# A change to a kernel

A Trainium2 kernel in raw Bass. Each change is traced through the code before it is run; then its result is given, and at the end why.

## The inputs

From the reference program:

~~~python
D_MODEL = 2048
BATCH = 1
SEQ = 512
DEPTH = 1
DEC_BATCH = 8
DEC_SEQ = 1
PAST_LEN = 1024
PAGE_SIZE = 128
MIX_WIDTH = D_MODEL
C_CONV = MIX_WIDTH // 2
N_HEADS = 8
HEAD_DIM = (MIX_WIDTH - C_CONV) // N_HEADS
ATTN_W = N_HEADS * HEAD_DIM
CONV_W = 31
N_IDX_HEADS = 16
D_IDX = 64
TOPK_MAX = 256
D_FF = 4 * D_MODEL
ROPE_THETA = 10000.0
EPS = 1e-6
Q_BLOCK = 128
IN_SPLITS = (C_CONV, 2 * C_CONV, 2 * C_CONV + ATTN_W, 2 * C_CONV + 2 * ATTN_W,
             2 * C_CONV + 3 * ATTN_W, 2 * C_CONV + 3 * ATTN_W + N_IDX_HEADS * D_IDX,
             2 * C_CONV + 3 * ATTN_W + N_IDX_HEADS * D_IDX + D_IDX)
D_IN = 2 * C_CONV + 3 * ATTN_W + N_IDX_HEADS * D_IDX + D_IDX + N_IDX_HEADS
kernel_name = 'hymba_conformer_dsa_step'
F32 = jnp.float32
_drawn_inputs = setup_inputs
def setup_inputs(seed: int = 0) -> dict:
    key = jax.random.key(seed)
    ks = iter(jax.random.split(key, 32))
    def nrm(shape, scale):
        return jax.random.normal(next(ks), shape, F32) * scale
    n_pages = PAST_LEN // PAGE_SIZE
    n_used = DEC_BATCH * n_pages
    n_pool = n_used + n_used // 4
    x_prompt = nrm((BATCH, SEQ, D_MODEL), 1.0)
    x_sample = nrm((DEC_BATCH, DEC_SEQ, D_MODEL), 1.0)
    cache_k = nrm((DEPTH, n_pool, PAGE_SIZE, N_HEADS, HEAD_DIM), 1.0)
    cache_v = nrm((DEPTH, n_pool, PAGE_SIZE, N_HEADS, HEAD_DIM), 1.0)
    cache_kidx = nrm((DEPTH, n_pool, PAGE_SIZE, D_IDX), 1.0)
    state_conv = nrm((DEPTH, DEC_BATCH, CONV_W - 1, C_CONV), 0.5)
    page_table = jax.random.permutation(next(ks), n_pool)[:n_used].reshape(DEC_BATCH, n_pages).astype(jnp.int32)
    c_prompt = nrm((BATCH, D_MODEL), 1.0)
    c_sample = nrm((DEC_BATCH, D_MODEL), 1.0)
    return {
        'x_prompt': x_prompt,
        'x_sample': x_sample,
        'cache_k': cache_k,
        'cache_v': cache_v,
        'cache_kidx': cache_kidx,
        'state_conv': state_conv,
        'page_table': page_table,
        'c_prompt': c_prompt,
        'c_sample': c_sample,
        'norm1_g': 1.0 + nrm((DEPTH, D_MODEL), 0.02),
        'w_ada': nrm((DEPTH, D_MODEL, 6 * D_MODEL), D_MODEL ** -0.5),
        'b_ada': nrm((DEPTH, 6 * D_MODEL), 0.02),
        'w_in': nrm((DEPTH, D_MODEL, D_IN), D_MODEL ** -0.5),
        'conv_w': nrm((DEPTH, CONV_W, C_CONV), CONV_W ** -0.5),
        'conv_b': nrm((DEPTH, C_CONV), 0.02),
        'conv_ln_g': 1.0 + nrm((DEPTH, C_CONV), 0.02),
        'conv_ln_b': nrm((DEPTH, C_CONV), 0.02),
        'w_out': nrm((DEPTH, MIX_WIDTH, D_MODEL), MIX_WIDTH ** -0.5),
        'norm2_g': 1.0 + nrm((DEPTH, D_MODEL), 0.02),
        'w_ff1': nrm((DEPTH, D_MODEL, D_FF), D_MODEL ** -0.5),
        'w_ff2': nrm((DEPTH, D_FF, D_MODEL), D_FF ** -0.5),
        'final_g': 1.0 + nrm((D_MODEL,), 0.02),
    }
def setup_inputs(seed=0):
    import zlib
    import numpy as np
    out = dict(_drawn_inputs(seed))
    spreads = {}
    factors = {'norm1_g': 2.83,
     'conv_b': 5.823,
     'conv_ln_g': 22.468,
     'conv_ln_b': 57.193,
     'norm2_g': 9.889,
     'final_g': 21.907}
    for name, (base, spread) in spreads.items():
        noise = np.random.default_rng([zlib.crc32(name.encode()), seed]).standard_normal(out[name].shape)
        drawn = base * np.exp(spread * noise) if base else spread * noise
        out[name] = __import__('jax').numpy.asarray(drawn.astype(out[name].dtype))
    for name, factor in factors.items():
        out[name] = (out[name] * factor).astype(out[name].dtype)
    return out
~~~

## The kernel

This version passes the check below. Parts that the changes do not touch are left out, as marked.

~~~python
import concourse.bass as bass
from concourse import mybir
F32 = mybir.dt.float32
F32R = mybir.dt.float32r
U32 = mybir.dt.uint32
I32 = mybir.dt.int32
ACT = mybir.ActivationFunctionType
ALU = mybir.AluOpType
AX = mybir.AxisListType.X
ds = bass.ds
P = 128
D = 2048
KT = D // P
NP = 512
NS = 8
N = NP + NS
NH = N // 2
QT = NP // P
# ... lines 19 to 21 left out
HI = 16
DI = 64
# ... lines 24 to 43 left out
T_QI, T_MISC, T_Q, T_K, T_V, T_CONV, T_OUT, T_FF = 0, 8, 9, 17, 25, 33, 49, 65
# ... lines 45 to 49 left out
MISC_SKIP = P - DI - HI
# ... lines 51 to 53 left out
def build(nc, a, o):
    def at(name, shape, dt, offset):
        return nc.alloc_sbuf_tensor_at(name, shape, dt, offset=offset)
# ... lines 57 to 61 left out
    def region(start):
        here = [start]
        def put(name, shape, dt=F32):
            t = at(name, shape, dt, here[0])
# ... lines 66 to 72 left out
    a_hi = keep("a_hi", [P, KT, N], F32R)
    a_lo = keep("a_lo", [P, KT, N], F32R)
# ... lines 75 to 86 left out
    X = keep.here[0]
# ... lines 88 to 90 left out
    ada_lo = at("ada_lo", [P, 2, 4 * 512], F32R, X)
    vrow = r0("vrow", [P, P])
    brow = r0("brow", [P, P])
    assert r0.here[0] <= act_at + 2 * 33280
    xtok = at("xtok", [P, 2, D], F32, X)
    s0 = region(X + 2 * 16640)
    xrow = s0("xrow", [NS, D])
    crow = s0("crow", [9, D])
    assert s0.here[0] <= X + 3 * 16640, s0.here
    kpair = at("kpair", [P, NS // 2, 2, 4, 2, DI], F32, w_at)
    kraw = at("kraw", [P, NS // 2, 2, 2, 4 * DI], F32, w_at + 16384)
    kisT = at("kisT", [P, NS // 2, PAST], F32, X + 16640)
    XT = X + 3 * 16640
    sx = region(XT)
    xT = sx("xT", [P, KT, N])
    stat = region(sx.here[0])
    rstd = stat("rstd", [P, N])
    sq = stat("sq", [P, 2, N])
    cwrow = at("cwrow", [W, C], F32, stat.here[0])
    t1 = stat("t1", [P, 2, N])
    prow = at("prow", [1, NS * PAGES], I32, stat.here[0])
    hs = stat("hs", [P, KT, NS])
    arow = stat("arow", [18, 512])
    csil = at("csil", [9, D], F32, XT)
    m0 = region(X)
# ... lines 116 to 122 stand in the diff
    rows = m0("rows", [P, 2, NS], U32)
    smask = m0("smask", [P, 2, NS])
    snew = m0("snew", [H, NS])
    m8 = m0("m8", [P, 4, 8])
    sm = at("sm", [H, TOPS + 1], F32, m0.here[0])
    sidx = m0("sidx", [NS, TOPS + 8])
    pq = m0("pq", [P, HI, NS])
    e0 = region(m0.here[0])
    iu = at("iu", [NS, 2, TOPS], U32, e0.here[0])
# ... lines 132 to 142 stand in the diff
    wisel = e0("wisel", [HI, NS, NS])
    qis = e0("qis", [DI, HI, NS])
    qisb = e0("qisb", [P, 2, HI])
    wib = e0("wib", [HI, NS])
    caus = e0("caus", [P, P])
    onehot = e0("onehot", [HI, NS, NS])
    ptab = e0("ptab", [NS, PAGES], I32)
    ptf = e0("ptf", [NS, PAGES])
    i8 = e0("i8", [NS, 2, 8], U32)
    wis8 = e0("wis8", [NS, HI])
    nw = e0("nw", [NS, HI * NS])
    l0 = region(m0.here[0])
    kg = l0("kg", [P, 2, C])
    vg = l0("vg", [P, 2, C])
    vh = l0("vh", [P, QT, P])
    pr = l0("pr", [P, 1280])
    qh = l0("qh", [P, N])
    qsb = l0("qsb", [P, H])
    u = l0("u", [P, W - 1 + NP])
    us = l0("us", [P, NS, W])
    ua = l0("ua", [P, N])
    sg = l0("sg", [P, N])
    ust = at("ust", [P, NS, W], F32, l0.here[0])
    acc = l0("acc", [P, 2, NP])
# ... lines 167 to 177 left out
    adl = at("adl", [P, 2, 4 * 512], F32, X + 16640)
    adl_hi = at("adl_hi", [P, 2, 4 * 512], F32R, X)
    adl_lo = at("adl_lo", [P, 2, 4 * 512], F32R, X + 2 * 16640)
    b_hi = at("b_hi", [P, FB, N], F32R, X)
    b_lo = at("b_lo", [P, FB, N], F32R, X + 16640)
    tl = region(act_at)
    grow = tl("grow", [P, D])
    yrow = tl("yrow", [P, 2, D])
    fsq = tl("fsq", [P, D])
    fstat = tl("fstat", [P, 5, 8])
    ps = nc.alloc_psum_tensor("ps", [P, 8, 512], F32)
    xspill = nc.dram_tensor("xspill", [P, KT * N], F32).ap()
    def sem(name):
        return nc.alloc_semaphore(name)
    raw_landed = [sem(f"raw_landed{i}") for i in range(RAW)]
    ada_landed = [sem(f"ada_landed{i}") for i in range(4)]
    adl_landed = [sem("adl_landed0"), sem("adl_landed1")]
    hi_done, lo_done, split_used = sem("hi_done"), sem("lo_done"), sem("split_used")
    acc_done = sem("acc_done")
    free_dve, free_act = sem("free_dve"), sem("free_act")
    c_in, vec_in, ident_in, const_in, pt_in, xs_in = (
        sem("c_in"), sem("vec_in"), sem("ident_in"), sem("const_in"), sem("pt_in"), sem("xs_in"))
    x_in = [sem("x_in0"), sem("x_in1")]
    ones_set, silu_sig, silu_done = sem("ones_set"), sem("silu_sig"), sem("silu_done")
    c_tr, c_ready, vec_tr, vec_ready = sem("c_tr"), sem("c_ready"), sem("vec_tr"), sem("vec_ready")
    x_tr, x_copied_dve, x_copied_act = sem("x_tr"), sem("x_copied_dve"), sem("x_copied_act")
    ada_hi_done, ada_lo_done, ada_used, ada_row, ada_tr, mod_done = (
        sem("ada_hi_done"), sem("ada_lo_done"), sem("ada_used"), sem("ada_row"), sem("ada_tr"), sem("mod_done"))
    sq_done, sq_summed, var_mm, var_done, std_done, rstd_done = (
# ... lines 207 to 213 stand in the diff
        sem("qis_set"), sem("pq_done"), sem("nw_mm"), sem("nw_done"), sem("kraw_in"))
    kid_tr, kis_act, kis_dve, qisb_set, sdots, srelu, ssum, sadd = (
        sem("kid_tr"), sem("kis_act"), sem("kis_dve"), sem("qisb_set"), sem("sdots"), sem("srelu"), sem("ssum"), sem("sadd"))
    k_copied, kv_tr, kv_staged = sem("k_copied"), sem("kv_tr"), sem("kv_staged")
    kv_stored = [sem("kv_stored0"), sem("kv_stored1")]
    idx_ready, idx_tr, rows_ready, snew_ready = sem("idx_ready"), sem("idx_tr"), sem("rows_ready"), sem("snew_ready")
    qh_set, s_mm, p_max, p_exp, p_inv, p_ready, p_tr, pT_ready, pv_mm, pv_out = (
        sem("qh_set"), sem("s_mm"), sem("p_max"), sem("p_exp"), sem("p_inv"), sem("p_ready"), sem("p_tr"),
        sem("pT_ready"), sem("pv_mm"), sem("pv_out"))
    vh_in, st_in, kg_in, vg_in, ridx_set = sem("vh_in"), sem("st_in"), sem("kg_in"), sem("vg_in"), sem("ridx_set")
    qsb_set, qb_mm, km_done, sT_tr, s_max, s_exp, s_ready, sp_tr, pTs_ready, pvs_mm, pvs_out = (
        sem("qsb_set"), sem("qb_mm"), sem("km_done"), sem("sT_tr"), sem("s_max"), sem("s_exp"), sem("s_ready"),
        sem("sp_tr"), sem("pTs_ready"), sem("pvs_mm"), sem("pvs_out"))
    u_ready, u_staged, us_stated, u_stored, state_out = (
        sem("u_ready"), sem("u_staged"), sem("us_stated"), sem("u_stored"), sem("state_out"))
    u_zero, conv_done = sem("u_zero"), sem("conv_done")
    mu_mm, csub, cnorm, csig_done, mix_done, mhi, mlo = (
        sem("mu_mm"), sem("csub"), sem("cnorm"), sem("csig_done"), sem("mix_done"), sem("mhi"), sem("mlo"))
    qlo, kpair_ready = sem("qlo"), sem("kpair_ready")
    x_updated, hb_done, bhi, blo = sem("x_updated"), sem("hb_done"), sem("bhi"), sem("blo")
    g_in, f_tr, f_sum, f_var, f_std, f_y = (
        sem("g_in"), sem("f_tr"), sem("f_sum"), sem("f_var"), sem("f_std"), sem("f_y"))
    y_stored = [sem("y_stored0"), sem("y_stored1")]
    def loop(eng, n, body, first=1, last=0):
        for i in range(min(first, n)):
            body(i)
        if n - first - last == 1:
            body(first)
        elif n - first - last > 1:
            with eng.Fori(first, n - last) as i:
                body(i)
        for i in range(max(n - last, first), n):
            body(i)
    def pick(t, i):
        return t[:, ds(i, 1), :].rearrange("p a n -> p (a n)")
    def pick2(t, i):
        return t[:, ds(i, 1), :].rearrange("p a (h n) -> p (a h) n", h=2)
# ... lines 251 to 267 left out
    with nc.Block() as block:
        @block.sync
        def _(sp):
# ... lines 271 to 282 left out
            for t in range(QT):
# ... lines 284 to 287 left out
            def load_ada(c):
                for g in range(4):
                    if not isinstance(c, int):
                        sp.wait_ge(ada_lo_done, 4 * (c - 1) + g + 1)
                    sp.dma_start(ada[:, g, :].rearrange("p (k n) -> p k n", k=4), w_ada[:, g, :, ds(c * 512, 512)]
                                 ).then_inc(ada_landed[g], 16)
            loop(sp, ADA_FIRST, load_ada)
# ... lines 295 to 299 left out
            def in_tile(T, col):
                load(T, lambda uu: w_in[:, uu, :, ds(col, P)])
            def ada_pair(c, e, n):
                for g in range(2):
                    if isinstance(n, int) and n == 0:
                        pass
                    elif isinstance(n, int) and n > 2 * ADA_OUT:
# ... lines 307 to 309 left out
                    sp.dma_start(adl[:, g, :].rearrange("p (k n) -> p k n", k=4), w_ada[:, 2 * e + g, :, ds(c * 512, 512)]
# ... lines 311 to 320 left out
            loop(sp, 6, lambda i: in_tile(T_QI + 2 + i, 5120 + (2 + i) * P), first=0)
            in_tile(T_MISC, MISC_COL)
            loop(sp, 24, lambda i: in_tile(T_Q + i, 2048 + i * P), first=0)
# ... lines 324 to 327 left out
            def conv_loop(j):
# ... lines 329 to 339 left out
                sp.dma_start(st[:], state[:, :, ds(j * P, P)]).then_inc(st_in, 16)
                if not isinstance(j, int) or j > 0:
                    sp.wait_ge(pv_mm, j)
                sp.dma_start(vh[:], kv_out[1][:, :, ds(j, 1), :].rearrange("p t a d -> p t (a d)")).then_inc(vh_in, 16)
# ... lines 344 to 347 left out
            loop(sp, CT, conv_loop, last=1)
# ... lines 349 to 356 left out
            def out_tiles(i):
                for e in range(2):
                    load(T_OUT + 2 + 2 * i + e, lambda uu: w_out[:, (uu + 2) % 4, :, ds((2 + 2 * i + e) * P, P)],
                         waits=(0, 2, None, 3))
                    ada_pair(ADA_FIRST + i + e, 1 - e, 2 * i + e + 1)
            loop(sp, KT // 2 - 1, out_tiles)
            def up_tile(b, i):
                load(T_FF + b * 16 + i, lambda uu: w_ff1[:, uu, :, ds((b * FB + i) * P, P)])
            def block_tiles(b, i0):
                with sp.Fori(i0, FB) as i:
                    up_tile(b, i)
                with sp.Fori(0, KT // 2) as i:
                    load(T_FF + b * 16 + 8 + i,
                         lambda uu: w_ff2[:, ds(b, 1), uu % 2, :, ds((2 * i + uu // 2) * P, P)].rearrange("p a k n -> p (a k) n"))
# ... lines 371 to 381 left out
        def _(pool):
            def split_lo(G, gp):
                for uu in range(4):
                    pool.wait_ge(hi_done, 4 * G + uu + 1)
                    nc.gpsimd.tensor_tensor(w_lo[:, 4 * gp + uu, :, :].rearrange("p k m -> p (k m)"), raw[:, uu, :],
                                            w_hi[:, 4 * gp + uu, :, :].rearrange("p k m -> p (k m)").bitcast(F32),
                                            ALU.subtract).then_inc(lo_done, 1)
# ... lines 389 to 393 left out
            with pool.Fori(0, NS // 2) as m:
                for e in range(2):
                    for page in range(PAGES):
                        r = pool.value_load(prow[0:1, ds(m * (2 * PAGES) + e * PAGES + page, 1)], min_val=0,
                                            max_val=a["cache_kidx"].shape[1] - 1)
                        pool.dma_start(kraw[32 * (page % 4):32 * (page % 4 + 1), ds(m, 1), page // 4, e, :].rearrange("p a d -> p (a d)"),
                                       kidx_pages[ds(r, 1)].rearrange("a (s k) d -> (a s) (k d)", k=4)).then_inc(kraw_in, 16)
# ... lines 401 to 404 left out
            loop(pool, 17, lambda i: split_pair(2 * i, 0), first=0)
            split_lo(34, 0)
            def gathers(j):
# ... lines 408 to 411 left out
                nc.gpsimd.tensor_copy(ridx[:], rows[:, :, ds(j, 1)].rearrange("p t a -> p (t a)")).then_inc(ridx_set, 1)
# ... lines 413 to 428 left out
            loop(pool, CT, conv_loop)
            for h in range(H):
                pool.wait_ge(mhi, h + 1)
                nc.gpsimd.tensor_tensor(a_lo[:, CT + h, :], q[:, h, :], a_hi[:, CT + h, :].bitcast(F32), ALU.subtract
# ... lines 433 to 436 left out
            loop(pool, (U_ALL // 4 - 51) // 2, lambda i: split_pair(51 + 2 * i, 1), first=0)
        @block.scalar
        def _(act):
            def copy(out, in_):
                return nc.scalar.activation(out, in_, ACT.Copy)
            def split_hi(G, gp, which=range(4)):
                for uu in which:
# ... lines 444 to 446 left out
                    copy(w_hi[:, 4 * gp + uu, :, :].rearrange("p k m -> p (k m)"), raw[:, uu, :]).then_inc(hi_done, 1)
            act.wait_ge(c_in, 32)
            nc.scalar.activation(csil[:], crow[:], ACT.Sigmoid).then_inc(silu_sig, 1)
            for n in range(1, 4 * QT, 2):
                act.wait_ge(x_tr, n + 1)
                t, g = n // 4, n % 4
                copy(xT[:, 4 * g:4 * g + 4, t * P:(t + 1) * P], ps[:, 4 + n % 4, :].rearrange("p (f n) -> p f n", f=4)
# ... lines 454 to 461 left out
            def hs_split(n):
                act.wait_ge(hs_done, n)
                copy(a_hi[:, :, NP:N], hs[:]).then_inc(hs_hi, 1)
            def norm_hi(n, shift):
                for f in range(KT):
                    act.wait_ge(t1_done, KT * n + f + 1)
                    nc.scalar.activation(a_hi[:, f, 0:NP], t1[:, f % 2, 0:NP], ACT.Identity,
                                         bias=mod[:, shift + f, 0:1]).then_inc(nhi_done, 1)
            def ada_high(c):
                for g in range(4):
# ... lines 472 to 476 left out
                    copy(ada_hi[:, g, :], ada[:, g, :]).then_inc(ada_hi_done, 1)
            def ada_rows(c, bank):
# ... lines 479 to 481 left out
                copy(arow[:], ps[0:18, bank, :]).then_inc(ada_row, 1)
# ... lines 483 to 494 left out
            for m in range(NS // 2):
                act.wait_ge(kid_tr, 2 * m + 2)
                copy(kisT[:, m, 512:1024].rearrange("p (s k) -> p s k", k=4),
                     ps[:, 5, :].rearrange("p (k s) -> p s k", k=4)).then_inc(kis_act, 1)
            loop(act, ADA_FIRST // 2 - 3, lambda i: ada_chunks(3 + i), first=0)
            split_hi(0, 0)
            ada_rows(ADA_FIRST - 1, 1)
            split_hi(1, 1)
            act.dma_start(xspill, xT[:].rearrange("p f n -> p (f n)")).then_inc(spilled, 16)
            act.wait_ge(ada_used, 4 * ADA_FIRST)
            hs_split(1)
            norm_hi(0, 0)
            def swap(T, tp, step):
                act.wait_ge(split_used, 4 * (T + 1))
                if not isinstance(T, int) or T >= 2:
                    act.wait_ge(free_dve, T - 1)
                for p0 in range(0, P, 2 * step):
                    copy(two(sw[p0:p0 + step, tp, :]), pair(tp)[p0 + step:p0 + 2 * step])
                    last = copy(two(sw[p0 + step:p0 + 2 * step, tp, :]), pair(tp)[p0:p0 + step])
                last.then_inc(swapped, 1)
            def qi_body(i):
                for e in range(2):
                    if isinstance(i, int) and i == 0:
                        act.wait_ge(spilled, 16)
# ... lines 519 to 524 stand in the diff
            copy(two(wiT[:]), pair(T_MISC)[DI:DI + HI]).then_inc(wi_ready, 1)
            copy(two(sw[0:32, 0, :]), pair(T_MISC)[32:64])
# ... lines 527 to 535 stand in the diff
            act.wait_ge(mt_act, 1)
            act.dma_start(o["kidx_prompt"].rearrange("l b (t p) d -> p (l b t) d", p=P),
                          kio[:, 0:QT * DI].rearrange("p (t d) -> p t d", d=DI)).then_inc(kidx_stored, 16)
            act.dma_start(o["kidx_sample"].rearrange("l b s d -> (l b s) d"), kio[0:NS, QT * DI:]).then_inc(kidx_stored, 16)
            for n in range(3 * HI):
                act.wait_ge(isc_done, n + 1)
                if n >= 2:
                    act.wait_ge(isc_added, n - 1)
                w = (n % 3 + 2) * P
                nc.scalar.activation(rs[:, n % 2, 0:w], ps[:, 4 + n % 4, 0:w], ACT.Relu, scale=DI ** -0.5).then_inc(isc_relu, 1)
            def q_body(i):
                for e in range(2):
                    b = 2 * i + e
                    T, tp = T_Q + b, (T_Q + e) % 2
                    if isinstance(i, int) and b == 0:
                        act.wait_ge(isc_added, 3 * HI)
                        act.wait_ge(nw_done, 1)
                        act.wait_ge(kidx_stored, 32)
                    else:
                        act.wait_ge(ssum, b)
                    copy(qisb[e * DI:(e + 1) * DI, e, :], qis[:, :, ds(b, 1)].rearrange("p h a -> p (h a)"))
                    copy(wib[:], wisel[:, ds(b, 1), :].rearrange("p a n -> p (a n)")).then_inc(qisb_set, 1)
                    act.wait_ge(sdots, b + 1)
                    for c in range(2):
                        last = nc.scalar.activation(rs[0:HI, c, :], ps[0:HI, 6 + c, :], ACT.Relu, scale=DI ** -0.5)
# ... lines 561 to 563 left out
            loop(act, 4, q_body)
            def kv_flush(n, slot, out, out_s, h):
# ... lines 566 to 568 left out
                copy(kvst[:, slot, :], ps[:, 4, :])
                copy(kvsts[:, slot, :], ps[0:NS, 5, 0:P]).then_inc(kv_staged, 1)
                act.wait_ge(kv_staged, n + 1)
                act.dma_start(out[:, :, ds(h, 1), :].rearrange("p t a d -> p t (a d)"),
                              kvst[:, slot, :].rearrange("p (t d) -> p t d", d=P)).then_inc(kv_stored[slot], 16)
                act.dma_start(out_s[:, ds(h, 1), :].rearrange("p a d -> p (a d)"), kvsts[:, slot, :]).then_inc(kv_stored[slot], 16)
            def k_body(i):
                for e in range(2):
# ... lines 577 to 582 left out
                    act.wait_ge(free_dve, T + 1)
                    copy(pick(k, n), kv[:, tp, :]).then_inc(k_copied, 1)
            loop(act, 4, k_body)
            def v_body(i):
                for e in range(2):
# ... lines 588 to 595 left out
                    copy(two(kv[:, tp, :]), pair(tp))
                    copy(vs[:, ds(n, 1), :].rearrange("p a n -> p (a n)"),
                         pair(tp)[:, 1, NH - NS:NH]).then_inc(free_act, 1)
                    split_hi(T + 2, tp)
            loop(act, 4, v_body)
            def head_out(jj):
                act.wait_ge(pv_mm, jj + 1)
                copy(q[:, ds(jj, 1), 0:NP].rearrange("p a n -> p (a n)"), ps[:, 7, :]).then_inc(pv_out, 1)
# ... lines 604 to 606 left out
            def row_p(jj):
                act.wait_ge(sp_tr, jj + 1)
                copy(pTs[:], ps[:, 6, 256:272].rearrange("p (t h) -> p t h", t=2)).then_inc(pTs_ready, 1)
            def store_u(jj):
                copy(ost[0:W - 1, :], ps[0:W - 1, 7, 384:512])
                copy(ost[32:32 + NS, :], ps[0:NS, 5, 384:512]).then_inc(u_staged, 1)
                act.wait_ge(u_staged, jj + 1)
                act.dma_start(o["conv_prompt"].rearrange("l b w c -> (l b w) c")[:, ds(jj * P, P)], ost[0:W - 1, :]
                              ).then_inc(u_stored, 16)
                act.dma_start(o["conv_sample"].rearrange("l b w c -> b (l w) c")[:, W - 2, ds(jj * P, P)], ost[32:32 + NS, :]
                              ).then_inc(u_stored, 16)
            def conv_body(j):
# ... lines 619 to 627 left out
                copy(qh[:], pick(q, j)).then_inc(qh_set, 1)
                if not first:
                    act.wait_ge(qb_mm, j)
                copy(qsb[:], q[:, :, ds(NP + j, 1)].rearrange("p h a -> p (h a)")).then_inc(qsb_set, 1)
# ... lines 632 to 640 left out
                copy(two(ua[:]), pair(pa)).then_inc(free_act, 1)
                split_hi(Ta + 3, 1 - pa, range(1))
                act.wait_ge(p_max, j + 1)
                for t in range(QT):
# ... lines 645 to 652 left out
                for t in range(QT):
# ... lines 654 to 660 left out
                copy(pr[:, 0:512], ps[:, 4, :])
                copy(pr[:, 512:896], ps[:, 5, 0:384])
                copy(pr[:, 896:1280], ps[:, 7, 0:384]).then_inc(pT_ready, 1)
# ... lines 664 to 667 left out
            loop(act, CT, conv_body, first=2)
# ... lines 669 to 675 left out
            for h in range(H):
                copy(a_hi[:, CT + h, :], q[:, h, :]).then_inc(mhi, 1)
# ... lines 678 to 682 left out
            for c in range(CT):
# ... lines 684 to 690 left out
                if c >= 1:
                    act.wait_ge(mix_done, c)
                    copy(a_hi[:, c - 1, :], conv[:, c - 1, :]).then_inc(mhi, 1)
            act.wait_ge(mix_done, CT)
            copy(a_hi[:, CT - 1, :], conv[:, CT - 1, :]).then_inc(mhi, 1)
            def ada_beside(i, e):
                for g in range(2):
                    act.wait_ge(adl_landed[g], 16 * (2 * i + e + 1))
                    act.wait_ge(ada_used, 4 * (ADA_FIRST + i) + 2 * e + g - 1)
                    copy(adl_hi[:, g, :], adl[:, g, :]).then_inc(ada_hi_done, 1)
            def out_body(i):
                for e in range(2):
# ... lines 703 to 715 left out
                    nc.scalar.activation(sq[:, e, :], pick(xT, 2 * i + e), ACT.Square).then_inc(sq_done, 1)
            loop(act, KT // 2, out_body)
# ... lines 718 to 723 left out
            def block_body(b, last=False):
                def up(i):
                    for e in range(2):
# ... lines 727 to 729 left out
                        copy(pick(b_hi, n), t1[:, e, :]).then_inc(bhi, 1)
                loop(act, FB // 2, up, first=0)
# ... lines 732 to 734 left out
                loop(act, FB // 2 - int(last), down, first=0)
# ... lines 736 to 739 left out
            for t in range(QT + 1):
                n = P if t < QT else NS
# ... lines 742 to 749 left out
                act.dma_start((o["y_prompt"].rearrange("b (t p) d -> p (b t) d", p=P)[:, t, :] if t < QT
# ... lines 751 to 755 left out
        def _(dve):
# ... lines 757 to 764 left out
            V.tensor_tensor(cT[:, :, 9:18], c_ps, cT[:, :, 0:9].bitcast(F32), ALU.subtract).then_inc(c_ready, 1)
# ... lines 766 to 771 left out
            for n in range(0, 4 * QT, 2):
# ... lines 773 to 776 left out
            dve.wait_ge(x_tr, 4 * QT + 1)
            V.tensor_copy(xT[:, :, NP:N], ps[:, 4, 0:KT * NS].rearrange("p (f n) -> p f n", f=KT)).then_inc(x_copied_dve, 1)
            def inv_std(n, width):
                dve.wait_ge(sq_summed, (KT, KT + CT, 2 * KT + CT)[n - 1])
                V.tensor_scalar(two(t1[:, 1, :]), ps[:, 6:8, 0:NH], 1.0 / width, EPS, ALU.mult, ALU.add).then_inc(var_done, 1)
# ... lines 782 to 788 left out
                V.scalar_tensor_tensor(rstd[:], sq[:, 0, :], 1.5, rstd[:], ALU.add, ALU.mult).then_inc(rstd_done, 1)
                dve.drain()
            def ada_low(c):
                for g in range(4):
# ... lines 793 to 795 left out
                    V.tensor_tensor(ada_lo[:, g % 2, :], ada[:, g, :], ada_hi[:, g, :].bitcast(F32), ALU.subtract
                                    ).then_inc(ada_lo_done, 1)
            def mods(c, bank):
                dve.wait_ge(ada_tr, c + 1)
                parts = ps[:, bank, 0:72].rearrange("p (f n) -> p f n", f=4)
                V.tensor_copy(mod[:, ds(4 * c, 4), :], parts[:, :, 0:9])
                dve.drain()
                V.tensor_tensor(mod[:, ds(4 * c, 4), :], mod[:, ds(4 * c, 4), :], parts[:, :, 9:18], ALU.add).then_inc(mod_done, 1)
# ... lines 804 to 808 left out
            def add_bias(f0, f1):
                V.tensor_tensor(mod[:, f0:f1, :], mod[:, f0:f1, :], bada[:, f0:f1].unsqueeze(2).broadcast_to([P, f1 - f0, 9]), ALU.add)
                dve.drain()
            def gains(n):
                V.scalar_tensor_tensor(gain[:, n, :, :], mod[:, 16 + 48 * n:32 + 48 * n, :], 1.0,
                                       vec[:, 16 * n:16 * n + 16].unsqueeze(2).broadcast_to([P, KT, 9]), ALU.add, ALU.mult)
# ... lines 815 to 823 left out
            loop(dve, ADA_FIRST // 2 - 3, lambda i: ada_chunks(3 + i), first=0)
# ... lines 825 to 827 left out
            def normed(n, shift, between=None):
                V.tensor_tensor(hs[:], xT[:, :, NP:N], rstd[:, NP:N].unsqueeze(1).broadcast_to([P, KT, NS]), ALU.mult)
# ... lines 830 to 832 left out
                V.tensor_tensor(hs[:], hs[:], mod[:, shift:shift + KT, 1:9], ALU.add).then_inc(hs_done, 1)
                dve.drain()
                def scaled(f):
# ... lines 836 to 838 left out
                        dve.wait_ge(nhi_done, KT * n + max(f - 1, 0))
                    V.scalar_tensor_tensor(t1[:, f % 2, 0:NP], xT[:, f, 0:NP], gain[:, n, f, 0:1], rstd[:, 0:NP],
                                           ALU.mult, ALU.mult).then_inc(t1_done, 1)
                def low(f):
                    dve.wait_ge(nhi_done, KT * n + f + 1)
                    V.scalar_tensor_tensor(a_lo[:, f, 0:NP], t1[:, f % 2, 0:NP], mod[:, shift + f, 0:1],
                                           a_hi[:, f, 0:NP].bitcast(F32), ALU.add, ALU.subtract).then_inc(nlo_done, 1)
                scaled(0)
                if between is not None:
                    between()
                dve.wait_ge(hs_hi, n + 1)
                V.tensor_tensor(a_lo[:, :, NP:N], hs[:], a_hi[:, :, NP:N].bitcast(F32), ALU.subtract).then_inc(nlo_done, 1)
                for f in range(KT):
                    if f + 1 < KT:
                        scaled(f + 1)
                    low(f)
            dve.wait_ge(ada_used, 4 * ADA_FIRST)
            normed(0, 0, lambda: (mods(ADA_FIRST - 2, 2), mods(ADA_FIRST - 1, 3)))
            add_bias(32, 4 * ADA_FIRST)
            def rotate(T, tp, cos, out):
                dve.wait_ge(swapped, T + 1)
                V.tensor_tensor(two(kv[:, tp, :]), pair(tp), two(rope[:, cos, :]), ALU.mult)
                V.tensor_tensor(sw[:, tp, :], sw[:, tp, :], rope[:, cos + 1, :], ALU.mult)
# ... lines 862 to 873 stand in the diff
            V.memset(qisb[DI:P, 0, :], 0.0)
            V.memset(qisb[0:DI, 1, :], 0.0)
            dve.wait_ge(wi_ready, 1)
            V.tensor_tensor(wisel[:], onehot[:], wiT[:, NP:N].unsqueeze(1).broadcast_to([HI, NS, NS]), ALU.mult)
            dve.drain()
            V.tensor_scalar(wisel[:], wisel[:], HI ** -0.5, None, ALU.mult)
            dve.wait_ge(mt_tr, 1)
            V.tensor_scalar(wtok[:], ps[:, 4, 0:QT * HI].rearrange("p (t h) -> p t h", t=QT), HI ** -0.5, None, ALU.mult)
            V.tensor_scalar(wis8[:], ps[0:NS, 5, 0:HI], HI ** -0.5, None, ALU.mult).then_inc(mt_dve, 1)
            dve.wait_ge(nw_mm, 1)
            V.tensor_scalar(nw[:], ps[0:NS, 5, 0:HI * NS], DI ** -0.5, 0.0, ALU.mult, ALU.max).then_inc(nw_done, 1)
            dve.drain()
            nw3 = nw[:].rearrange("p (h b) -> p h b", h=HI)
            V.tensor_tensor(nw3, nw3, wis8[:].unsqueeze(2).broadcast_to([NS, HI, NS]), ALU.mult)
            dve.drain()
            V.tensor_tensor(nw3, nw3, ident[0:NS, 0:NS].unsqueeze(1).broadcast_to([NS, HI, NS]), ALU.mult)
            dve.drain()
            V.tensor_reduce(ssc[:, PAST:NK], nw[:], AX, ALU.add)
            off = [0, P, 3 * P, 6 * P]
            for n in range(3 * HI):
                t, h = n % 3 + 1, n // 3
                w = (t + 1) * P
                dve.wait_ge(isc_relu, n + 1)
# ... lines 897 to 899 left out
                else:
                    V.scalar_tensor_tensor(s_t, rs[:, n % 2, 0:w], wtok[:, t, h:h + 1], s_t, ALU.mult, ALU.add
# ... lines 902 to 904 left out
            for t in range(1, QT):
                diag = sc[:, off[t] + t * P:off[t] + (t + 1) * P]
                V.tensor_tensor(diag, diag, caus[:], ALU.add)
            V.tensor_scalar(sc[:, 0:P], caus[:], MASKED / FUTURE, None, ALU.mult)
            dve.drain()
            def top_prompt():
                for t in range(1, QT):
                    V.max(m8[:, t, :], sc[:, off[t]:off[t] + (t + 1) * P])
                dve.drain()
                for t in range(1, QT):
# ... lines 915 to 917 left out
            def q_body(i):
                for e in range(2):
                    b = 2 * i + e
                    T, tp = T_Q + b, (T_Q + e) % 2
                    rotate(T, tp, 0, pick(q, b))
# ... lines 923 to 926 left out
                    else:
                        V.tensor_tensor(ssc[:, 0:512], ssc[:, 0:512], ps[0:NS, 6, :], ALU.add)
                        V.tensor_tensor(ssc[:, 512:1024], ssc[:, 512:1024], ps[0:NS, 7, :], ALU.add).then_inc(sadd, 1)
# ... lines 930 to 932 left out
            loop(dve, 4, q_body)
            V.tensor_scalar(sc[:, P:], sc[:, P:], TAKEN_BELOW, MASKED, ALU.is_gt, ALU.mult)
            def top_rows(r):
# ... lines 936 to 940 left out
                V.tensor_copy(sidx[:, ds(r * 8, 8)], i8[:, 0, :])
                dve.drain()
            def k_body(i):
                for e in range(2):
# ... lines 945 to 949 left out
                    rotate(T, tp, 0, kv[:, tp, :])
                    top_rows(2 * n)
                    top_rows(2 * n + 1)
            loop(dve, 4, k_body)
            loop(dve, 16, lambda r: top_rows(16 + r), first=0)
# ... lines 955 to 961 left out
            V.scalar_tensor_tensor(fi[:, 1, :], fi[:, 0, :], -float(PAGE), sidx[:, 0:TOPS], ALU.mult, ALU.add)
            V.tensor_scalar(fi[:, 2, :], sidx[:, 0:TOPS], float(PAST), None, ALU.is_ge)
            for page in range(PAGES):
                V.tensor_scalar(fi[:, 3, :], fi[:, 0, :], float(page), ptf[:, page:page + 1], ALU.is_equal, ALU.mult)
                dve.drain()
                V.scalar_tensor_tensor(fi[:, 1, :], fi[:, 3, :], float(PAGE), fi[:, 1, :], ALU.mult, ALU.add)
# ... lines 968 to 970 left out
            V.tensor_tensor(pq[:, 0:H, :], q[:, :, NP:N], k[:, :, NP:N], ALU.mult).then_inc(idx_ready, 1)
# ... lines 972 to 974 left out
            V.tensor_scalar(snew[:], ps[0:H, 6, 40:48], -MASKED, MASKED, ALU.mult, ALU.add)
            dve.drain()
            V.scalar_tensor_tensor(snew[:], ps[0:H, 6, 32:40], SCALE, snew[:], ALU.mult, ALU.add).then_inc(snew_ready, 1)
# ... lines 978 to 981 left out
            def taps(k0, k1):
                for w in range(k0, k1):
                    if w < 2:
                        V.tensor_scalar(acc[:, w, :], u[:, w:w + NP], cwb[:, w:w + 1], None, ALU.mult)
                    else:
                        V.scalar_tensor_tensor(acc[:, w % 2, :], u[:, w:w + NP], cwb[:, w:w + 1], acc[:, w % 2, :],
                                               ALU.mult, ALU.add)
                    if w % 2:
                        dve.drain()
            def lag_scores(jj):
# ... lines 992 to 995 left out
                V.tensor_copy(cwb[:], pick(cw, jj))
                dve.drain()
                V.tensor_reduce(sT[:], kg[:].rearrange("p t (h d) -> p t h d", h=H), AX, ALU.add)
                dve.drain()
                for t in range(2):
                    last = V.tensor_scalar(sT[:, t, :], sT[:, t, :], SCALE, smask[:, t, ds(jj, 1)], ALU.mult, ALU.add)
                last.then_inc(km_done, 1)
                taps(0, 10)
            def lag_softmax(jj):
                dve.wait_ge(sT_tr, jj + 1)
                V.tensor_copy(sm[:, 0:TOPS], ps[0:H, 6, 0:TOPS])
                V.tensor_copy(sm[:, TOPS:TOPS + 1], snew[:, ds(jj, 1)])
# ... lines 1008 to 1036 left out
            def conv_body(j):
# ... lines 1038 to 1064 left out
                V.tensor_tensor(us[:, :, W - 1], ua[:, NP:N], sg[:, NP:N], ALU.mult).then_inc(u_ready, 1)
# ... lines 1066 to 1077 left out
            for c in range(CT):
                V.tensor_tensor(conv[:, c, :], conv[:, c, :], t1[:, 0, :], ALU.subtract).then_inc(csub, 1)
            inv_std(2, C)
            def c_low(c):
                dve.wait_ge(mhi, H + c + 1)
                V.tensor_tensor(a_lo[:, c, :], conv[:, c, :], a_hi[:, c, :].bitcast(F32), ALU.subtract).then_inc(mlo, 1)
# ... lines 1084 to 1089 left out
            def residual(units, m, gate, tp):
# ... lines 1091 to 1097 left out
                V.tensor_tensor(hs[:, tp, :], acc_p[:, 1, NP - NH:NH], gs, ALU.mult).then_inc(free_dve, 1)
                dve.drain()
                V.tensor_tensor(xm[:, NP:N], xm[:, NP:N], hs[:, tp, :], ALU.add).then_inc(x_updated, 1)
# ... lines 1101 to 1132 left out
            def up(b, i):
                for e in range(2):
# ... lines 1135 to 1141 left out
                    V.tensor_tensor(pick(b_lo, n), t1[:, e, :], pick(b_hi, n).bitcast(F32), ALU.subtract).then_inc(blo, 1)
# ... lines 1143 to 1151 left out
            for t in range(QT + 1):
                n = P if t < QT else NS
                dve.wait_ge(f_sum, t + 1)
                V.tensor_scalar(fstat[0:n, t, 1:2], fstat[0:n, t, 0:1], 1.0 / D, EPS, ALU.mult, ALU.add).then_inc(f_var, 1)
# ... lines 1156 to 1169 left out
        def _(pe):
            mm, tr = nc.tensor.matmul, nc.tensor.transpose
# ... lines 1172 to 1188 left out
            for n in range(4 * QT):
# ... lines 1190 to 1206 left out
            def sum_squares(f, count, slot, n):
                pe.wait_ge(sq_done, n + 1)
                for h in range(2):
                    last = mm(ps[:, 6 + h, 0:NH], ones[:], sq[:, slot, h * NH:(h + 1) * NH], start=(f == 0), stop=(f == count - 1))
                last.then_inc(sq_summed, 1)
                return last
            def ada_group(bank, kt0, hi_, lo_):
                for kk in range(4):
                    for n, w in enumerate((hi_, lo_)):
                        last = mm(ps[0:18, bank, :], cT[:, kt0 + kk, :], w[:, kk * 512:(kk + 1) * 512],
# ... lines 1217 to 1261 left out
            loop(pe, ADA_FIRST // 2 - 3, lambda i: ada_chunks(3 + i), first=0)
            pe.wait_ge(mod_done, ADA_FIRST - 2)
            mod_tr(ADA_FIRST - 1, 3)
            def halves(T, tp, gp, uu, kk, kt, x_hi, x_lo, start, stop, skip=0):
                whi, wlo = w_hi[:, 4 * gp + uu, kk, skip:P], w_lo[:, 4 * gp + uu, kk, skip:P]
                out = [ps[0:P - skip, 2 * tp + h, 0:NH] for h in range(2)]
                for w, x, first, end in ((whi, x_hi, start, False), (whi, x_lo, False, False), (wlo, x_hi, False, stop)):
                    for h in range(2):
                        last = mm(out[h], w, x[:, kt, h * NH:(h + 1) * NH], start=first, stop=end)
# ... lines 1271 to 1304 left out
                        last = product(t, n, n % 4)
                    last.then_inc(split_used, 4)
            def normed_ready(n):
                def ready(kt):
                    pe.wait_ge(nlo_done, (KT + 1) * n + kt + 2)
                return ready
            def qi_body(i):
                for e in range(2):
                    T = 2 * i + e
                    tile(T, e, T, e, (free_dve, T - 1))
            two_tiles(T_QI, [(mod_done, ADA_FIRST)], normed_ready(0))
            with pe.Fori(1, 4) as i:
                qi_body(i)
            tile(T_MISC, 0, T_MISC, 0, (free_dve, T_MISC - 1), skip=MISC_SKIP)
            pe.wait_ge(wi_ready, 1)
            for t in range(QT):
                transpose(ps[:, 4, t * HI:(t + 1) * HI], wiT[:, t * P:(t + 1) * P])
            transpose(ps[0:NS, 5, 0:HI], wiT[:, NP:N])
            pe.wait_ge(free_dve, T_MISC + 1)
            for t in range(QT):
                transpose(ps[:, 6, t * DI:(t + 1) * DI], kiT[0:DI, t * P:(t + 1) * P])
            transpose(ps[0:NS, 7, 0:DI], kiT[0:DI, NP:N]).then_inc(mt_tr, 1)
            pe.wait_ge(pq_done, 1)
# ... lines 1328 to 1343 stand in the diff
                    T, tp = T_Q + b, (T_Q + e) % 2
                    first = isinstance(i, int) and b == 0
                    def dots():
                        pe.wait_ge(ident_in, 16)
                        if first:
                            pe.wait_ge(isc_relu, 3 * HI)
                        pe.wait_ge(qisb_set, b + 1)
                        if not first:
                            pe.wait_ge(sadd, b)
                        mm(ps[0:HI, 6, 0:HI], qisb[:, e, :], ident[:, 0:HI], start=True, stop=True)
                        for c in range(2):
                            last = mm(ps[0:HI, 6 + c, :], qisb[:, e, :],
                                      kisT[:, ds(i, 1), c * 512:(c + 1) * 512].rearrange("p a n -> p (a n)"), start=True, stop=True)
                        last.then_inc(sdots, 1)
                    tile(T, tp, T, tp, (free_dve, T - 1), mid=dots)
                    pe.wait_ge(ident_in, 16)
                    pe.wait_ge(srelu, b + 1)
                    for c in range(2):
                        last = mm(ps[0:NS, 6 + c, :], wib[:], rs[0:HI, c, :], start=True, stop=True)
                    last.then_inc(ssum, 1)
            loop(pe, 4, q_body)
            def kv_transposes(n, slot_tp, ready):
                pe.wait_ge(*ready)
                if not isinstance(n, int) or n >= 1:
                    pe.wait_ge(kv_staged, n)
                for t in range(QT):
                    transpose(ps[:, 4, t * P:(t + 1) * P], kv[:, slot_tp, t * P:(t + 1) * P])
                transpose(ps[0:NS, 5, 0:P], kv[:, slot_tp, NP:N]).then_inc(kv_tr, 1)
            def k_body(i):
                for e in range(2):
# ... lines 1374 to 1376 left out
                    tile(T, tp, T, tp, (free_dve, T - 1),
                         mid=None if first else lambda: kv_transposes(n - 1, 1 - tp, (free_dve, T)))
            loop(pe, 4, k_body)
            def v_body(i):
                for e in range(2):
                    n = 2 * i + e
                    T, tp = T_V + n, (T_V + e) % 2
                    if isinstance(i, int):
                        free = (free_dve, T - 1)
                        ready = (free_dve, T_V) if n == 0 else (free_act, n)
# ... lines 1387 to 1389 left out
            loop(pe, 4, v_body)
            p_at = [0, 512, 896, 1152]
            def broadcast_q(jj):
# ... lines 1393 to 1396 left out
                for h in range(H):
                    last = mm(ps[:, 4 + h // 4, h % 4 * P:(h % 4 + 1) * P], qsb[:, h:h + 1].broadcast_to([P, P]), ident[:],
                              start=True, stop=True)
                last.then_inc(qb_mm, 1)
            def weighted_v(jj):
                pe.wait_ge(vh_in, 16 * (jj + 1))
                pe.wait_ge(pT_ready, jj + 1)
                for s in range(QT):
                    last = mm(ps[:, 7, s * P:512], vh[:, s, :], pr[:, p_at[s]:p_at[s] + (QT - s) * P], start=(s == 0),
                              stop=(s == QT - 1))
# ... lines 1407 to 1424 left out
            def row_output(jj):
# ... lines 1426 to 1430 left out
                for h in range(H):
                    for t in range(2):
                        mm(ps[:, 6, 288 + h:289 + h], vg[:, t, h * P:(h + 1) * P], pTs[:, t, h:h + 1], start=(t == 0), stop=(t == 1))
                mm(ps[:, 6, 304:312], ones[0:H, :], dg[:], start=True, stop=True).then_inc(pvs_mm, 1)
            def u_transposes(jj):
                pe.wait_ge(ident_in, 16)
                pe.wait_ge(u_ready, jj + 1)
                transpose(ps[0:W - 1, 7, 384:512], u[:, NP:NP + W - 1])
                return transpose(ps[0:NS, 5, 384:512], us[:, :, W - 1])
            def conv_body(j):
# ... lines 1441 to 1448 left out
                if first:
# ... lines 1450 to 1454 left out
                    for b in range(NS):
                        mm(ps[0:H, 6, 32 + b:33 + b], pq[:, 0:H, b], ones[:, 0:1], start=True, stop=True)
                    mm(ps[0:H, 6, 40:48], ssc[:, 0:1].broadcast_to([NS, H]), ident[0:NS, 0:NS], start=True, stop=True
# ... lines 1458 to 1463 left out
                for t in range(QT):
                    last = mm(where[t], qh[:, t * P:(t + 1) * P], k[:, ds(j, 1), 0:(t + 1) * P].rearrange("p a n -> p (a n)"),
# ... lines 1466 to 1480 left out
                for s in range(QT):
                    for t in range(s, QT):
# ... lines 1483 to 1486 left out
            loop(pe, CT, conv_body)
# ... lines 1488 to 1591 left out
def constants():
# ... lines 1593 to 1595 left out
    for name, width in (("", P), ("i", DI)):
        half = width // 2
# ... lines 1598 to 1622 left out
~~~

## The check

Each version is built for the chip and then run in the instruction-level simulator with its race detector on. The run must end, and the outputs must be finite and agree with the reference within bounds. A version can fail by a data race, a semaphore race, a deadlock, NaN or inf, wrong values, a read of memory that it has not written, or a refusal by the build. The simulator fills memory that was never written with NaN and refuses most reads of bytes that still belong to an earlier tile.

## Change 1, to the kernel above

~~~diff
--- before.py
+++ after.py
@@ -116,7 +116,8 @@
     q = m0("q", [P, H, N])
     k = m0("k", [P, H, N])
     conv = m0("conv", [P, CT, N])
-    qi = at("qi", [P, HI // 2, N], F32, X + 2 * 16640)
+    qiw = [at("qiw0", [P, HI // 2, NP - P], F32R, X), at("qiw1", [P, HI // 2, NP - P], F32R, X + 2 * 16640)]
+    qid = at("qid", [P, HI // 2, NS], F32, X + 12288)
     sc = m0("sc", [P, 1280])
     wtok = m0("wtok", [P, QT, HI])
     vs = m0("vs", [P, H, NS])
@@ -132,11 +133,13 @@
     rope = e0("rope", [P, 4, N])
     sw = e0("sw", [P, 2, N])
     kv = e0("kv", [P, 2, N])
-    kiT = e0("kiT", [P, N])
+    kiT = e0("kiT", [DI, N])
+    ki_hi = e0("ki_hi", [P, NP], F32R)
+    ki_lo = e0("ki_lo", [P, NP], F32R)
     wiT = e0("wiT", [HI, N])
     kvst = at("kvst", [P, 2, QT * P], F32, X + 2 * 16640)
     kvsts = at("kvsts", [NS, 2, P], F32, X + 2 * 16640 + 4096)
-    kio = at("kio", [P, QT * DI + DI], F32, X)
+    kio = e0("kio", [P, QT * DI + DI])
     fi = at("fi", [NS, 4, TOPS], F32, e0.here[0])
     rs = e0("rs", [P, 2, 512])
     ssc = e0("ssc", [NS, NK + 7])
@@ -207,7 +210,8 @@
         sem("sq_done"), sem("sq_summed"), sem("var_mm"), sem("var_done"), sem("std_done"), sem("rstd_done"))
     t1_done, nhi_done, nlo_done, gain_done = sem("t1_done"), sem("nhi_done"), sem("nlo_done"), sem("gain_done")
     hs_done, hs_hi, spilled, reloaded = sem("hs_done"), sem("hs_hi"), sem("spilled"), sem("reloaded")
-    swapped, ki_dup, wi_ready = sem("swapped"), sem("ki_dup"), sem("wi_ready")
+    swapped, wi_ready, qi_hi_done, qi_lo_done, ki_hi_done, ki_lo_done = (
+        sem("swapped"), sem("wi_ready"), sem("qi_hi_done"), sem("qi_lo_done"), sem("ki_hi_done"), sem("ki_lo_done"))
     mt_tr, mt_dve, mt_act, kidx_stored = sem("mt_tr"), sem("mt_dve"), sem("mt_act"), sem("kidx_stored")
     isc_done, isc_relu, isc_added = sem("isc_done"), sem("isc_relu"), sem("isc_added")
     qis_set, pq_done, nw_mm, nw_done, kraw_in = (
@@ -519,6 +523,9 @@
                         act.wait_ge(nlo_done, KT + 1)
                     swap(2 * i + e, e, 32)
                     split_hi(2 * i + e + 2, e)
+                    act.wait_ge(free_dve, 2 * i + e + 1)
+                    copy(qiw[e][0:DI, ds(2 * i, 1), :].rearrange("p a n -> p (a n)"), kv[0:DI, e, P:NP])
+                    copy(qiw[e][DI:P, ds(2 * i + 1, 1), :].rearrange("p a n -> p (a n)"), kv[DI:P, e, P:NP]).then_inc(qi_hi_done, 1)
             loop(act, 4, qi_body)
             act.wait_ge(split_used, 4 * (T_MISC + 1))
             act.wait_ge(free_dve, T_MISC - 1)
@@ -527,9 +534,10 @@
             copy(two(sw[32:64, 0, :]), pair(T_MISC)[0:32]).then_inc(swapped, 1)
             split_hi(T_MISC + 2, 0)
             act.wait_ge(free_dve, T_MISC + 1)
-            copy(kiT[DI:P, :], kiT[0:DI, :]).then_inc(ki_dup, 1)
-            copy(qis[:].rearrange("p (m e) b -> p m e b", e=2)[:, :, 0, :], qi[0:DI, :, NP:N])
-            copy(qis[:].rearrange("p (m e) b -> p m e b", e=2)[:, :, 1, :], qi[DI:P, :, NP:N]).then_inc(qis_set, 1)
+            copy(ki_hi[0:DI, :], kiT[:, 0:NP])
+            copy(ki_hi[DI:P, :], kiT[:, 0:NP]).then_inc(ki_hi_done, 1)
+            copy(qis[:].rearrange("p (m e) b -> p m e b", e=2)[:, :, 0, :], qid[0:DI, :, :])
+            copy(qis[:].rearrange("p (m e) b -> p m e b", e=2)[:, :, 1, :], qid[DI:P, :, :]).then_inc(qis_set, 1)
             act.wait_ge(mt_tr, 1)
             copy(kio[:, 0:QT * DI], ps[:, 6, 0:QT * DI])
             copy(kio[0:NS, QT * DI:], ps[0:NS, 7, 0:DI]).then_inc(mt_act, 1)
@@ -862,12 +870,32 @@
                 dve.drain()
                 V.tensor_tensor(out, kv[:, tp, :], sw[:, tp, :], ALU.add).then_inc(free_dve, 1)
             dve.wait_ge(const_in, 112)
-            loop(dve, 4, lambda i: [rotate(2 * i + e, e, 2, pick(qi, 2 * i + e)) for e in range(2)])
+            def qi_low(i, e):
+                dve.wait_ge(qi_hi_done, 2 * i + e + 1)
+                for half in range(2):
+                    top, other = slice(half * DI, half * DI + DI), slice(DI - half * DI, P - half * DI)
+                    w = qiw[e][:, ds(2 * i + half, 1), :]
+                    V.tensor_tensor(w[other].rearrange("p a n -> p (a n)"), kv[top, e, P:NP],
+                                    w[top].rearrange("p a n -> p (a n)").bitcast(F32), ALU.subtract)
+                V.tensor_copy(qid[:, ds(2 * i + e, 1), :].rearrange("p a n -> p (a n)"), kv[:, e, NP:N]).then_inc(qi_lo_done, 1)
+            def qi_body(i):
+                for e in range(2):
+                    rotate(2 * i + e, e, 2, kv[:, e, :])
+                    if e:
+                        qi_low(i, 0)
+                    elif not isinstance(i, int) or i > 0:
+                        qi_low(i - 1, 1)
+            loop(dve, 4, qi_body)
+            qi_low(3, 1)
+            dve.drain()
             dve.wait_ge(swapped, T_MISC + 1)
             V.tensor_tensor(two(kv[0:DI, 0, :]), pair(T_MISC)[0:DI], two(rope[0:DI, 2, :]), ALU.mult)
             V.tensor_tensor(sw[0:DI, 0, :], sw[0:DI, 0, :], rope[0:DI, 3, :], ALU.mult)
             dve.drain()
-            V.tensor_tensor(kiT[0:DI, :], kv[0:DI, 0, :], sw[0:DI, 0, :], ALU.add).then_inc(free_dve, 1)
+            V.tensor_tensor(kiT[:], kv[0:DI, 0, :], sw[0:DI, 0, :], ALU.add).then_inc(free_dve, 1)
+            dve.wait_ge(ki_hi_done, 1)
+            V.tensor_tensor(ki_lo[0:DI, :], kiT[:, 0:NP], ki_hi[0:DI, :].bitcast(F32), ALU.subtract)
+            V.tensor_tensor(ki_lo[DI:P, :], kiT[:, 0:NP], ki_hi[0:DI, :].bitcast(F32), ALU.subtract).then_inc(ki_lo_done, 1)
             dve.wait_ge(qis_set, 1)
             V.tensor_tensor(pq[0:DI, :, :], qis[:], kiT[0:DI, NP:N].unsqueeze(1).broadcast_to([DI, HI, NS]), ALU.mult
                             ).then_inc(pq_done, 1)
@@ -1328,16 +1356,17 @@
             pe.wait_ge(mt_dve, 1)
             mm(ps[0:NS, 5, 0:HI * NS], ones[0:DI, 0:NS], pq[0:DI, :, :].rearrange("p h b -> p (h b)"), start=True, stop=True
                ).then_inc(nw_mm, 1)
-            pe.wait_ge(ki_dup, 1)
+            pe.wait_ge(ki_lo_done, 1)
+            pe.wait_ge(qi_lo_done, T_MISC)
             pe.wait_ge(mt_act, 1)
             pe.wait_ge(nw_done, 1)
             for n in range(3 * HI):
                 t, h = n % 3 + 1, n // 3
                 if n >= 4:
                     pe.wait_ge(isc_relu, n - 3)
-                rows_ = slice(h % 2 * DI, h % 2 * DI + DI)
-                mm(ps[:, 4 + n % 4, 0:(t + 1) * P], qi[rows_, h // 2, t * P:(t + 1) * P], kiT[rows_, 0:(t + 1) * P],
-                   start=True, stop=True).then_inc(isc_done, 1)
+                w = qiw[h // 2 % 2][:, h // 4 * 2 + h % 2, (t - 1) * P:t * P]
+                mm(ps[:, 4 + n % 4, 0:(t + 1) * P], w, ki_hi[:, 0:(t + 1) * P], start=True, stop=False)
+                mm(ps[:, 4 + n % 4, 0:(t + 1) * P], w, ki_lo[:, 0:(t + 1) * P], start=False, stop=True).then_inc(isc_done, 1)
             def q_body(i):
                 for e in range(2):
                     b = 2 * i + e
~~~

### Trace

1. The hunks, in order.
   - Layout: `qi` becomes `qiw0` at X, `qiw1` at X+33280 (each F32R [P, 8, 384]) and `qid` at X+12288.
   - e0: `kiT` narrows to 64 partitions, `ki_hi` and `ki_lo` are new, and `kio` moves from X into e0.
   - Semaphores: `ki_dup` goes; `qi_hi_done`, `qi_lo_done`, `ki_hi_done`, `ki_lo_done` arrive.
   - ACT `qi_body`: two copies of `kv` into `qiw[e]`.
   - ACT misc: `ki_hi` replaces the duplication, and `qis` is read from `qid`.
   - DVE: `rotate` now goes into `kv` in place, `qi_low` is added, then a drain and `ki_lo`.
   - PE: new waits, and two F32R matmuls per score in banks 4 to 7.

2. Bytes at X. `qiw0` takes 8*384*4 = 12288, so `qid` starts at its end and closes at X+12544. `qiw1` ends at X+45568, below XT = X+49920. `kisT` at X+16640 is untouched. The earlier holder of X is `ada_lo`, read by PE; ACT runs `act.wait_ge(ada_used, 4 * ADA_FIRST)` before `norm_hi`, and so before any `qiw` write, and DVE has the same wait before `qid`. `xrow` and `crow` under `qiw1` were consumed before the x copies on which the norm depends.

3. e0 growth: 2048 + 2048 + 1280 = 5376 bytes. Does e0 now outgrow its space? Sum: rope 8320, sw and kv 8320, kiT 2080, ki_hi and ki_lo 4096, wiT 2080, kio 1280, rs 4096, ssc 4128, the small ones from wisel to nw 2400; 36800 in all. The visible part of l0, from the same start, is 8192+8192+2048+5120+2080+32+2176+992+2080+2080+4096 = 37088. The overlay l0 already reaches farther, so space closes.

4. The shift moves e0's tail over other live tiles. m0 places e0 at XT+7488, so e0 ends at XT+44288. `rstd` is at XT+33280, `sq` to 39520, `t1` to 43680, `hs` to 44192, then `arow`.
   - `rs` and `ssc` now lie over `rstd`, `sq` and `t1`; they are written after the qi phase, and ACT's first swap waits `nlo_done, KT + 1`, after all norm reads.
   - `nw` meets 96 bytes of `arow`. PE's `mod_tr(ADA_FIRST - 1, 3)` precedes `mods`, which DVE finished long before `nw`.
   - `caus` (42816 to 43328), `onehot` and `ptab` are now in `t1` slot 1, where before they were in `sq`. They are filled by DMAs whose waits are in left-out lines. `rope`, which also gates `const_in`, lies over `xT`, so some norm wait must exist for it; whether it covers the last `t1` read is not printed. This stays an open, small risk.

5. DVE loop by hand. i=0: `rotate(0)` puts its sum in `kv[:, 0, :]`, free_dve 1; `rotate(1)` in `kv[:, 1, :]`, free_dve 2; `qi_low(0, 0)` waits qi_hi_done 1. i=1: `rotate(2)` overwrites kv slot 0 after that wait and DVE's own reads, so ACT has finished with it too. `qi_low(0, 1)` waits 2, before `rotate(3)` overwrites slot 1. Last: `qi_low(2, 1)` waits 6 inside i=3, `qi_low(3, 0)` waits 7, `qi_low(3, 1)` waits 8. Are the read-after-writes ordered? `qi_hi_done` follows ACT's wait on `free_dve`, which is the completion of the sum, so the engine hazard the Trainium skill describes for back-to-back Vector operations does not arise.

6. Could the new waits form a cycle? ACT for T waits `free_dve, 2 * i + e + 1`; DVE's `rotate(T)` needs swapped T+1, which ACT gave just before. Ahead of `rotate(T)` DVE needs at most qi_hi_done T-1 (for T=2, value 1), given by ACT one trip earlier. PE needs free_dve T-1 and the weight splits, which ACT issues before its new wait. No cycle follows.

7. Halves and indices. half 0: `top` 0:64, `other` 64:128; half 1: `top` 64:128, `other` 0:64. Block 2i holds the even head's high part in the lower partitions and its low part above; block 2i+1 is the reverse. Both Vector inputs start at the same partition, so the skill's different-quadrant hazard is absent. Blocks 0..7 are all written over all 128 partitions. PE reads `qiw[h // 2 % 2]`, block `h // 4 * 2 + h % 2`: h=0 gives tile 0 block 0; h=7 gives e=1, i=1, block 3; h=15 gives e=1, block 7. Column `(t - 1) * P` is token t*P, since P was dropped. All match.

8. Arithmetic: K=128 with [hi; lo] against `ki_hi` repeated in both halves gives (hi+lo)·k_hi, and the second matmul adds (hi+lo)·k_lo. The order of halves is irrelevant, because `ki_hi` and `ki_lo` are alike in both. `start=True` then `start=False` on the same columns accumulates, as the skill's PSUM rules give; no other group opens in that bank in between, and at most 512 columns are used. `isc_done` is on the second matmul.

9. Misc ki. `kiT` completes at free_dve 9, ACT writes `ki_hi`, DVE waits ki_hi_done 1, writes `ki_lo`, and PE waits ki_lo_done 1. PE's other wait, `qi_lo_done, T_MISC`, is 8, equal to eight `qi_low` calls. `kv[0:DI, 0, :]` is rewritten only after `qi_low(3, 1)` and a drain. ACT's `qis` copies read `qid` after free_dve 9, raised past that drain, so all eight `qid` copies are visible.

10. Reuse afterwards. `pick(q, 0)` overwrites `qiw0` and `qid` from DVE. DVE has by then taken isc_relu up to 48, each after PE's `isc_done`, and `qis_set`. `kvst` over `qiw1` is written by ACT after isc_done 48. `kio` is drained by the kidx DMAs; ACT waits `kidx_stored, 32` before `q_body`, and l0 reuses those bytes only later. The removed `ki_dup` wait is carried by the `ki_lo_done` chain.

11. Weighing: the riskiest new access with printed lines is the kv slot rewritten by `rotate(2)` while ACT copies it; `dve.wait_ge(qi_hi_done, 2 * i + e + 1)` closes it. The constants now lying over `t1` remain the only unproved point, and no printed line shows a fault there. The forecast is that the version passes.

Verdict before the run: it passes the check (chance of passing: 80 in 100).

### Result

The version failed with a data race.

~~~text
RaceCondition: Single-core race (core 0)
WRITE(kv_101) without proper synchronization with prior op READ(kv_101) which is DVE instruction #155, but this WRITE is only synchronized with DVE instructions through #154.
Prior Instruction I-3907 : DVE TensorTensor wait:S[qi_hi_done]>=1 out=[dt.float32r@qiw0_85_set+196608:[[3072, 64], [1, 384]]] in=[dt.float32@kv_101_set+128:[[1040, 64], [1, 384]], dt.float32@qiw0_85_set:[[3072, 64], [1, 384]]] op=AluOpType.subtract 
Current Instruction I-3920 : DVE TensorTensor wait:S[swapped]>=R[DVE_tmp_3917] out=[dt.float32@kv_101_set:[[1040, 128], [1, 520]]] in=[dt.float32@ps_set:[[4096, 128], [512, 2], [1, 260]], dt.float32@rope_99_set+1040:[[2080, 128], [1, 520]]] op=AluOpType.mult 
~~~

## Trying a fix

The prior READ, #155, waits `qi_hi_done` >= 1 and writes partitions 64:128 of `qiw0`: it is the first subtraction of `qi_low(0, 0)`, reading `kv` slot 0. The current WRITE waits `swapped` by register and fills slot 0: the first product of `rotate(2)` in the `Fori`. ACT gives `swapped` 3 after its wait for `free_dve` 2, the sum of `rotate(1)` just before `qi_low(0, 0)`, so the wait reaches only #154. No drain lies between read and write. The change set this off by adding this read of `kv`; step 5 took queue order for completion. `qi_low(i - 1, 1)` directly before `rotate(2 * i + 1)` has the same slip in slot 1. A repair must complete the reads before either rewrite; a drain ending `qi_low` covers both slots and every trip.

~~~diff
--- before.py
+++ after.py
@@ -879,4 +879,5 @@
                                     w[top].rearrange("p a n -> p (a n)").bitcast(F32), ALU.subtract)
                 V.tensor_copy(qid[:, ds(2 * i + e, 1), :].rearrange("p a n -> p (a n)"), kv[:, e, NP:N]).then_inc(qi_lo_done, 1)
+                dve.drain()
             def qi_body(i):
                 for e in range(2):
~~~

Each `qi_low` now ends with its two subtractions and its `qid` copy complete, so the next `rotate` may rewrite either slot of `kv`. The drain waits on no other engine and changes no count: `qi_lo_done` still reaches 8, and no bytes move. The remaining risk is a fault further on that this one hid, in the score matmuls or in the shifted tail of e0, whose constant loads stand in left-out lines. Those accesses looked ordered, so passing is likely. Chance of passing: 85 in 100.

The patched version passed the check.

The pass confirms the missing order in `kv`; that version was not run on a chip. The patch cures the fault and keeps the whole change. The `dve.drain()` that already stood after the last `qi_low(3, 1)` is now redundant and could go. No run tested the slot 1 rewrite alone; its own need of the drain is read from the printed code.

## Why change 1 failed

The rule that decides the case comes from the race message: for DVE, issue order does not count as order, even for a write after a read. A drain must stand between them, or the writer's wait must reach an increment from the reader or from a DVE compute instruction after it; the message counts the DVE instructions that the wait covers "through #154".

In the kernel before the change, during the qi tiles, the last reader of a `kv` slot was the sum that raises `free_dve`, which ACT's `swap` awaited two tiles later.

Whether a chip would go wrong is unclear (not run). The Trainium skill measures stale data for a same-engine read after write and calls the Vector queue strict FIFO; the pair here is a write after a read.

The trace in hindsight. Step 5 went wrong: "`rotate(2)` overwrites kv slot 0 after that wait and DVE's own reads, so ACT has finished with it too". The ACT half holds. Step 11 then chose this very rewrite as the riskiest, but weighed it only against ACT's copies. `dve.wait_ge(qi_hi_done, 2 * i + e + 1)` does close those, but it stands before the reads in `qi_low` and so cannot cover them. The constants over `t1` were therefore not "the only unproved point".

The printed code showed the gap. The only increment in `qi_low` was `qi_lo_done`, and the only printed wait on that is PE's much later `pe.wait_ge(qi_lo_done, T_MISC)`. The diff itself put a drain after `qi_low(3, 1)`, just before `kv` slot 0 is rewritten for the misc tile, and none inside the loop between a `qi_low` and the next `rotate`.

The space sums of step 3, 36800 and 37088, recount correctly. Step 4's open point about the constants over `t1` did not show as a fault: the patched version keeps that layout and passes in the simulator. Step 10 overstates the reach of `pick(q, 0)`: it covers 2080 bytes at X, inside `qiw0`, and `qid` at X+12288 is reached only by heads 5 and 6 of `q`. The slip is harmless, because those heads are written later still.

To carry over. When a change adds a reader to a buffer slot that the same Vector queue rewrites, find a drain between the two, or a semaphore raised by that reader or by a later compute instruction of the same queue and reached by the writer's wait. A wait placed before the reader cannot cover the reader.
